# A change to a kernel

A Trainium2 kernel in raw Bass for eight cores. Each change is traced through the code before it is run; then its result is given, and at the end why.

## The inputs

From the reference program:

~~~python
D_MODEL = 1024
BATCH = 4
SEQ = 4096
DEPTH = 1
N_Q_HEADS = 16
N_KV_HEADS = 4
HEAD_DIM = 64
Q_WIDTH = N_Q_HEADS * HEAD_DIM
KV_WIDTH = N_KV_HEADS * HEAD_DIM
WINDOW = 128
BLOCK = 128
GMLP_WIDTH = 1024
GMLP_GROUPS = 8
GMLP_GROUP_DIM = GMLP_WIDTH // GMLP_GROUPS
CHUNK = 128
D_FF = 4 * D_MODEL
LN_EPS = 1e-5
DEEPNORM_ALPHA = (2 * DEPTH) ** 0.25
DEEPNORM_BETA = (8 * DEPTH) ** -0.25
IN_SPLITS = (Q_WIDTH, KV_WIDTH, KV_WIDTH, 2 * GMLP_WIDTH, D_MODEL, D_MODEL)
IN_WIDTH = sum(IN_SPLITS)
kernel_name = "hybrid_swa_gmlp_gated_deepnorm"
def setup_inputs(seed: int = 0) -> dict:
    key = jax.random.key(seed)
    ks = jax.random.split(key, 18)
    f32 = jnp.float32
    L = DEPTH
    def nrm(k, shape, s):
        return jax.random.normal(k, shape, f32) * s
    return {
        "x": jax.random.normal(ks[0], (BATCH, SEQ, D_MODEL), f32),
        "w_in": nrm(ks[1], (L, D_MODEL, IN_WIDTH), D_MODEL ** -0.5),
        "b_in": nrm(ks[2], (L, IN_WIDTH), 0.02),
        "attn_sinks": nrm(ks[3], (L, N_Q_HEADS), 0.5),
        "gmlp_ln_g": 1.0 + nrm(ks[4], (L, GMLP_WIDTH), 0.05),
        "gmlp_ln_b": nrm(ks[5], (L, GMLP_WIDTH), 0.02),
        "gmlp_w_s": nrm(ks[6], (L, GMLP_GROUPS, CHUNK, CHUNK), CHUNK ** -0.5),
        "gmlp_b_s": 1.0 + nrm(ks[7], (L, GMLP_GROUPS, CHUNK), 0.1),
        "w_branch_attn": nrm(ks[8], (L, Q_WIDTH, D_MODEL), Q_WIDTH ** -0.5),
        "w_branch_gmlp": nrm(ks[9], (L, GMLP_WIDTH, D_MODEL), GMLP_WIDTH ** -0.5),
        "w_out": nrm(ks[10], (L, D_MODEL, D_MODEL), DEEPNORM_BETA * D_MODEL ** -0.5),
        "ln1_g": 1.0 + nrm(ks[11], (L, D_MODEL), 0.05),
        "ln1_b": nrm(ks[12], (L, D_MODEL), 0.02),
        "w_up": nrm(ks[13], (L, D_MODEL, D_FF), D_MODEL ** -0.5),
        "w_down": nrm(ks[14], (L, D_FF, D_MODEL), DEEPNORM_BETA * D_FF ** -0.5),
        "ln2_g": 1.0 + nrm(ks[15], (L, D_MODEL), 0.05),
        "ln2_b": nrm(ks[16], (L, D_MODEL), 0.02),
    }
~~~

## The kernel

This version passes the check below. Parts that the changes do not touch are left out, as marked.

~~~python
import contextlib
import numpy as np
import concourse.bass as bass
import concourse.mybir as mybir
from concourse.bass_utils import run_bass_kernel_spmd
F32 = mybir.dt.float32
BF16 = mybir.dt.bfloat16
AF = mybir.ActivationFunctionType
ALU = mybir.AluOpType
AX = mybir.AxisListType
D = 1024
SEQ = 4096
# ... lines 13 to 27 left out
    def wait_ge(self, sem, value):
        if self.met.get(id(sem), 0) < value:
            self.raw.wait_ge(sem, value)
            self.met[id(sem)] = value
def build_program():
# ... lines 33 to 52 left out
    with contextlib.ExitStack() as st:
        def sb(name, shape, dt=F32):
            return st.enter_context(nc.sbuf_tensor(name, list(shape), dt))
        def sems(names):
            return [st.enter_context(nc.semaphore(n)) for n in names.split()]
# ... lines 58 to 69 left out
        scr = sb("scr", [128, 12, 512], F32)
# ... lines 71 to 87 left out
        ps = st.enter_context(nc.psum_tensor("ps", [128, 8, 512], F32))
# ... lines 89 to 119 left out
        rowz, ones1 = scr[0:1, 0:2, :].rearrange("p a n -> p (a n)"), scr[0:1, 2, 0:128]
        def h2(i):
            return scr[:, i:i + 2, :].rearrange("p a n -> p (a n)")
# ... lines 123 to 140 left out
        where = {}
        seven = (0, 1, 2)
        ups = [(q, fi, 0) for q in (0, 1) for fi in range(8)]
        mlp = []
        for q in range(4):
            rest = [("up", q, fi, th) for th in ((1,) if q < 2 else (0, 1)) for fi in range(8) if ("up", q, fi, th) not in mlp]
            mlp += rest[:-8] if q == 3 else rest
            if q in seven:
                nxt = [("up", q + 1, fi, 1 if q == 0 else 0) for fi in range(2)]
                mlp += [("w", q, m, j) for m, j in (
                    (1, 0), (7, 0), (1, 1), (7, 1), (1, 2), (7, 2), (2, 0), (2, 1), (2, 2), (6, 0), (6, 1), (4, 0), (4, 1), (5, 0), (6, 2), (5, 1),
                    (1, 3), (3, 0), (4, 2), (7, 3), (5, 2), (3, 1), (2, 3), (6, 3), (3, 2), (4, 3), (5, 3))]
                mlp += [nxt[0], ("w", q, 3, 3), nxt[1]]
            elif q < 3:
                mlp += [("down", q, blk) for blk in range(NB)]
            else:
# ... lines 157 to 176 stand in the diff
        def t_buf(m, j):
# ... lines 178 to 189 stand in the diff
            "v_warm v_ones1 v_zero v_xc v_wz v_bz v_mh v_vx v_hg v_ws v_id v_on v_Cg v_ng v_n4 v_zt v_zs v_za v_ze v_vl v_s1 v_sg "
            "v_V v_mx v_nm v_dn v_rc v_ab v_mb v_m1 v_mT v_r1 v_os v_oa v_oe v_af v_x1 v_h v_xa v_r2 v_me v_ye v_y1 v_y "
            "v_fs v_fa v_S v_W v_ad v_xw")
        (g_zr, g_or, g_yr, g_on, g_kk, g_kv, g_k0, g_v0, g_bs, g_y, g_ad) = sems("g_zr g_or g_yr g_on g_kk g_kv g_k0 g_v0 g_bs g_y g_ad")
        d_rowz, d_sx, d_sw, d_bcol, d_tri, d_ws, d_id, d_Cg, d_brow, d_mask, d_sink, d_mask0, d_ln, d_bzv, d_xh = sems(
            "d_rowz d_sx d_sw d_bcol d_tri d_ws d_id d_Cg d_brow d_mask d_sink d_mask0 d_ln d_bzv d_xh")
        d_ring = sems(" ".join("d_ring%d" % i for i in range(NSLOT)))
        d_x = [sems(" ".join("d_x%d_%d" % (th, i) for i in range(4))) for th in range(2)]
        d_wz = [sems(" ".join("d_wz%d_%d" % (h, i) for i in range(4))) for h in range(2)]
        d_xr = sems("d_xr0 d_xr1 d_xr2")
        d_y = sems(" ".join("d_y%d" % i for i in range(NB)))
# ... lines 201 to 205 left out
        def _(raw):
# ... lines 207 to 209 left out
            def take(b, sem, value):
                if b in held:
                    pe.wait_ge(*held[b])
                held[b] = (sem, value)
                return b
            def next_bank(n=1):
                if n == 2 and turn[0] % 2:
                    turn[0] += 1
                b = turn[0] % 8
                turn[0] += n
                return b
# ... lines 221 to 232 left out
            def zv_first():
# ... lines 234 to 245 left out
                for th, second in ((0, 0), (1, 0), (0, 1), (1, 1)):
                    for kp in (2 * second, 2 * second + 1):
                        for half in ((1, 0) if th == 0 and kp == 0 else (0, 1)):
# ... lines 249 to 252 left out
                            if kp == 0 and half == 0:
                                pe.wait_ge(a_wz, 1)
# ... lines 255 to 257 left out
                            for b4 in range(4):
                                b = 4 * half + b4
                                if kp % 2 == 0:
                                    take(b, v_zt, n + 4 * half + b4 + 1)
# ... lines 262 to 267 left out
            def zv_block(g, blk):
                b2 = next_bank(2)
                for half in range(2):
                    take(b2 + half, v_zt, 32 + 8 * (g - 1) + blk + 1)
# ... lines 272 to 277 left out
                where["zv", g, blk] = b2
            def zu(g, e, th):
                i = e * 2 + th
                weights(g, ZU + e // 4)
                b = take(i % 6, a_zu, 16 * g + i + 1)
                c0 = e % 4 * 128
                mm8(ps[:, b, :], lambda k: w8(slot(g, ZU + e // 4))[:, k, c0:c0 + 128], lambda k: xp[th][:, k, :]).then_inc(p_zu, 1)
                where["zu", g, i] = b
            def spatial_bias():
                pe.wait_ge(v_ws, 1)
                pe.wait_ge(v_on, 1)
                for half in range(2):
                    take(6 + half, v_Cg, 4 * half + 4)
                    raw.matmul(ps[:, 6 + half, :], lhsT=ones, rhs=wsTb[:, 4 * half:4 * half + 4, :].rearrange("p g t -> p (g t)"),
                               start=True, stop=True).then_inc(p_cb, 1)
            def spatial(g, gi):
                for th in range(2):
                    pe.wait_ge(v_vl, 8 * g + 4 * th + 4)
                    b = take(6 + th, v_s1, 16 * g + gi * 2 + th + 1)
                    for b4 in range(4):
                        ins = raw.matmul(ps[:, b, b4 * 128:(b4 + 1) * 128], lhsT=vln[:, th * 4 + b4, gi * 128:(gi + 1) * 128],
                                         rhs=wsTb[:, gi, :], start=True, stop=True)
                    ins.then_inc(p_sp, 1)
            def key(g, c, part, i):
# ... lines 302 to 305 left out
                b = take((16 + turn_k[0]) % 6, a_k, 4 * (i + 1))
                turn_k[0] += 1
                mm8(ps[:, b, 0:n], lambda k: w8(slot(g, KV))[:, k, c * 128:(c + 1) * 128], lambda k: xp[part][:, k, :]).then_inc(p_k, 1)
                where["k", g, c, part] = b
            def value(g, b0, i):
                n = 1 if b0 == 0 else 2
                b = take((16 + turn_k[0]) % 6, v_V, i + 1)
# ... lines 313 to 319 left out
                where["v", g, b0] = b
            def query(g, e, th, b):
                weights(g, Q + e // 4)
                take(b, a_q, 16 * g + th * 8 + e + 1)
                c0 = e % 4 * 128
                mm8(ps[:, b, :], lambda k: w8(slot(g, Q + e // 4))[:, k, c0:c0 + 128], lambda k: xp[th][:, k, :]).then_inc(p_q, 1)
                where["q", g, e, th] = b
            def gate(g, kind, e, th, b):
                n = (GB if kind == "g_gb" else GA) + e // 2
                weights(g, n)
                take(b, a_g, 32 * g + gate_no(kind, e, th) + 1)
# ... lines 331 to 333 left out
                where[kind, g, e, th] = b
            def branch(g, kind, e, th, b):
                m = gate_no(kind, e, th)
                c0 = e % 2 * 128
                if kind == "b_gb":
                    pe.wait_ge(v_sg, 16 * g + 16)
                    take(b, v_mb, 16 * g + m + 1)
                    w, src = w8(slot(g, GB + e // 2), 2048, 4096), sgT
                else:
                    pe.wait_ge(a_AT, 8 * g + 4 * th + 4)
                    take(b, v_m1, 16 * g + m - 16 + 1)
                    w, src = w8(slot(g, GA + e // 2), 2048, 4096), attnT
                mm8(ps[:, b, :], lambda k: w[:, k, c0:c0 + 128], lambda k: src[:, th, k, :]).then_inc(p_b, 1)
                where[kind, g, e, th] = b
            def dense_unit(g, u, b):
                if u[0] == "q":
                    query(g, u[1], u[2], b)
                elif u[0][0] == "g":
# ... lines 352 to 354 left out
            def scores(g, p):
                th, hk, bb = units[2 * p]
                blk = th * 4 + bb
                pe.wait_ge(a_q, 16 * g + th * 8 + 2 * hk + 2)
                pe.wait_ge(a_k, 24 if g == 0 else 40)
                if g > 0:
                    pe.wait_ge(g_k0, g)
                for i in range(4):
                    take(i, v_mx, 64 * g + 4 * p + 2 + i // 2 * 2)
# ... lines 364 to 372 left out
            def transposes(g, t):
                pe.wait_ge(v_id, 1)
                pe.wait_ge(a_e, 64 * g + 2 * t + 2)
                take(4, a_PT, 32 * g + t + 1)
                PTp = ps[:, 4, :].bitcast(BF16)
                p16 = scr[:, 4 + t % 3, :].bitcast(BF16)[:, 0:768]
# ... lines 379 to 381 left out
            def values(g, t):
                th, hk, bb = units[t]
                blk = th * 4 + bb
                pe.wait_ge(a_PT, 32 * g + t + 1)
                pe.wait_ge(v_V, 5 if g == 0 else 9)
                pe.wait_ge(a_vs, 9 * g + 9)
# ... lines 388 to 391 left out
                take(5, v_ab, 32 * g + t + 1)
                pts = scr[:, 7 + t % 2, :].bitcast(BF16)[:, 0:768].rearrange("p (a i q) -> p a i q", a=2, i=3)
# ... lines 394 to 399 left out
            def turned(g, j):
                pe.wait_ge(v_ab, 32 * g + 4 * j + 4)
                take(4, a_AT, 8 * g + j + 1)
# ... lines 403 to 407 left out
            def out_proj(g, blk):
                th, c0 = blk // 4, blk % 4 * 128
                b2 = next_bank(2)
                pe.wait_ge(v_mT, 16 * g + 8 * th + 8)
                for half in range(2):
                    weights(g, O + half)
                    take(b2 + half, v_r1, 8 * g + blk + 1)
                    ins = mm8(ps[:, b2 + half, :], lambda k: mixT[:, th, k, c0:c0 + 128], lambda k: w8(slot(g, O + half))[:, k, :])
                ins.then_inc(p_o, 1)
                where["o", g, blk] = b2
            def x1_turned(g, blk):
                pe.wait_ge(a_xb, 8 * g + blk + 1)
                b = take(next_bank(), a_xT, 8 * g + blk + 1)
                XT = ps[:, b, :].bitcast(BF16)
                xb = scr[:, 6 + blk % 3, :].bitcast(BF16)
                for e in range(8):
                    ins = raw.transpose(out=XT[:, e * 128:(e + 1) * 128], in_=xb[:, e * 128:(e + 1) * 128], identity=identb[:])
                ins.then_inc(p_x, 1)
                where["x", g, blk] = b
            def up(g, q, fi, th):
                i = up_no[q, fi, th]
# ... lines 429 to 435 stand in the diff
            def down(g, q, blk):
                th, c0 = blk // 4, blk % 4 * 128
                b2 = next_bank(2)
                for half in range(2):
# ... lines 440 to 446 stand in the diff
                                         rhs=wd[:, fi % 4, half * 512:(half + 1) * 512], start=(fi == 0), stop=(fi == 7))
                ins.then_inc(p_dn, 1)
                where["dn", g, q, blk] = b2
            def down_last(g, blk):
                th, c0 = blk // 4, blk % 4 * 128
                b2 = next_bank(2)
                for ip, (n0, n) in enumerate(((0, 512), (512, 256), (768, 128), (896, 128))):
                    b = take((b2 + ip) % 8, v_r2, 8 * g + blk + 1 + ip)
                    for fi in range(8):
                        wd = ring[slot(g, DN[3] + fi // 4) % NSLOT][:, :].rearrange("p (f n) -> p f n", f=4)
                        ins = raw.matmul(ps[:, b, 0:n], lhsT=hid(3, th)[:, fi, c0:c0 + 128],
                                         rhs=wd[:, fi % 4, n0:n0 + n], start=(fi == 0), stop=(fi == 7))
                    ins.then_inc(p_dn, 1)
                    where["dn_last", ip] = b
# ... lines 461 to 471 stand in the diff
                    pe.wait_ge(v_S, ns + 2)
                    pe.wait_ge(v_W, nt + 4)
                    b = take(next_bank(), v_xw, n_xw * g + xw_no[q, 4, j])
# ... lines 475 to 481 stand in the diff
                    pe.wait_ge(v_S, ns + 10)
                    pe.wait_ge(v_W, nt + 6)
                    b = take(next_bank(), v_xw, n_xw * g + xw_no[q, 3, j])
                    lhs, rhs = S2, T2
                elif m == 5:
                    pe.wait_ge(a_t, n_t * g + t_no[q, 6, j])
                    lhs, rhs = h1[:, 0:4], T1
                elif m == 3:
                    pe.wait_ge(v_S, ns + 11)
# ... lines 491 to 497 stand in the diff
                for k in range(4):
                    ins = raw.matmul(ps[:, b, :], lhsT=lhs[:, k, j * 128:(j + 1) * 128], rhs=rhs[:, k, :],
                                     start=(m in (1, 6, 7) and k == 0), stop=(k == 3), skip_group_check=True)
                ins.then_inc(p_w, 1)
                where["w", g, q, m, j] = b
            turn_k = [0]
            n_k, n_v = 0, 0
            for g in range(NG):
                turn_k[0] = 0
                if g == 0:
                    zv_first()
                else:
                    for blk in range(NB):
                        zv_block(g, blk)
                if g == 0:
                    for i in range(13):
                        zu(g, i // 2, i % 2)
                    spatial_bias()
                    zu(g, 6, 1)
                    zu(g, 7, 0)
                    spatial(g, 0)
                    zu(g, 7, 1)
                else:
# ... lines 521 to 528 stand in the diff
                        n_k += 1
                    else:
                        value(g, part, n_v)
                        n_v += 1
                    if gi is not None:
                        spatial(g, gi)
                for e in range(8):
                    query(g, e, 0, (16 + turn_k[0] + e) % 6)
                    if g == 0 and e == 1:
                        spatial(g, 7)
                i = 0
                for p, part in enumerate(steps):
# ... lines 541 to 562 left out
                for u in late:
                    dense_unit(g, u, next_bank())
                for e in range(8):
                    gate(g, "g_ga", e, 1, next_bank())
                    branch(g, "b_ga", e, 1, next_bank())
# ... lines 568 to 571 left out
                for blk in range(4, 8):
                    for u in ups[2 * blk - 8:2 * blk - 6]:
                        up(g, *u)
                    out_proj(g, blk)
                for blk in range(4, 8):
                    x1_turned(g, blk)
                    for u in ups[2 * blk:2 * blk + 2]:
                        up(g, *u)
                for u in mlp:
                    if u[0] == "up":
                        up(g, *u[1:])
                    elif u[0] == "w":
                        seventh(g, *u[1:])
                    elif g == NG - 1 and u[1:] == (3, NB - 1):
# ... lines 586 to 589 left out
        def _(raw):
            act = Once(raw)
            def func(out, in_, f, bias=0.0, scale=1.0):
                return raw.activation(out=out, in_=in_, func=f, bias=bias, scale=scale)
            def z_gelu(g, blk):
# ... lines 595 to 600 left out
                func(zt, zt, AF.Gelu_apprx_tanh).then_inc(a_z, 1)
            def zu(g, e, th):
# ... lines 603 to 605 left out
                func(uT[:, e, th * 512:(th + 1) * 512], ps[:, where["zu", g, e * 2 + th], :], AF.Gelu_apprx_tanh,
                     bias=bcol[:, 8 + e:9 + e]).then_inc(a_zu, 1)
            def key(g, c, part, i):
                act.wait_ge(p_k, i + 1)
                act.wait_ge(v_zt, 32 + 8 * g)
                b = where["k", g, c, part]
                t0, n = {"h": (0, 128), 0: (128, 512), 1: (640, 512)}[part]
                for half in range(2):
# ... lines 614 to 616 left out
                    for pd in (pr, po):
                        func(kdT[pd, hk, t0:t0 + n], ps[pr, b, 0:n], AF.Identity, bias=bcol[pr, 48 + hk:49 + hk]).then_inc(a_k, 1)
            def split(g, b0):
# ... lines 620 to 628 left out
                if b0 + n > lo:
                    func(Vlo[0:64, lo - 1:b0 + n - 1, :, 0:64], Vaug[0:64, lo:b0 + n, :, 0:64], AF.Copy).then_inc(a_vs, 1)
                func(Vhi[64:128, b0:hi, :, 0:64], Vaug[64:128, b0:hi, :, 0:64], AF.Copy).then_inc(a_vs, 1)
            def query(g, e, th):
                act.wait_ge(p_q, 16 * g + th * 8 + e + 1)
                act.wait_ge(v_vl, 8 * g + 8)
                func(qT[:, th, e // 2, :, e % 2, :], ps[:, where["q", g, e, th], :].rearrange("p (s q) -> p s q", s=8), AF.Identity,
                     bias=bcol[:, e:e + 1]).then_inc(a_q, 1)
            def gate(g, kind, e, th):
# ... lines 638 to 642 left out
                func(scr[:, 9 + n % 3, :], ps[:, where[kind, g, e, th], :], AF.Tanh, bias=hgate[:, c:c + 1], scale=0.5).then_inc(a_g, 1)
            def dense_unit(g, u):
                if u[0] == "q":
                    query(g, u[1], u[2])
                elif u[0][0] == "g":
                    gate(g, u[0], u[1], u[2])
            def exps(g, t):
# ... lines 650 to 654 left out
                p16 = scr[:, 4 + t % 3, :].bitcast(BF16)[:, 0:768].rearrange("p (a n) -> p a n", a=2)
                for sub in range(2):
                    func(p16[:, :, sub * 192:(sub + 1) * 192], mv[:, sub], AF.Exp,
                         bias=amx[:, j % 3, 8 + 2 * bb + sub:9 + 2 * bb + sub], scale=0.125).then_inc(a_e, 1)
            def sink_exps(g, j):
                act.wait_ge(g_bs, 8 * g + j + 1)
                func(bes[:, j % 3, 16:32], bes[:, j % 3, 0:16], AF.Exp, scale=-1.0).then_inc(a_bs, 1)
            def transposed(g, t):
# ... lines 663 to 665 left out
                func(scr[:, 7 + t % 2, :].bitcast(BF16)[:, 0:768], ps[:, 4, :].bitcast(BF16)[:, 0:768], AF.Copy).then_inc(a_PT, 1)
            def turned(g, j):
                th, hk, _ = units[4 * j]
                act.wait_ge(p_A, 8 * g + j + 1)
                func(attnT[:, th, 2 * hk:2 * hk + 2, :].rearrange("p c (s q) -> p s c q", s=8),
                     ps[:, 4, :].bitcast(BF16).rearrange("p (s c q) -> p s c q", s=8, c=2), AF.Copy).then_inc(a_AT, 1)
            def x1_cast(g, blk):
                act.wait_ge(v_x1, 8 * g + blk + 1)
                if blk >= 3:
                    act.wait_ge(p_x, 8 * g + blk - 2)
                func(scr[:, 6 + blk % 3, :].bitcast(BF16), x1[:, blk, :], AF.Copy).then_inc(a_xb, 1)
            def x1_turned(g, blk):
                act.wait_ge(p_x, 8 * g + blk + 1)
                c0 = blk % 4 * 128
                func(x1T[:, blk // 4, :, c0:c0 + 128], ps[:, where["x", g, blk], :].bitcast(BF16).rearrange("p (e t) -> p e t", e=8),
                     AF.Copy).then_inc(a_xT, 1)
            def up(g, q, fi, th):
                i = up_no[q, fi, th]
# ... lines 684 to 691 stand in the diff
                if blk >= 2:
                    act.wait_ge(a_s2, 8 * g + blk - 1)
                raw.activation(out=h2(4 + 2 * (blk % 2)), in_=x1[:, blk, :], func=AF.Square, bias=t[:, 1:2], scale=1.0,
                               accum_out=t[:, 2:3]).then_inc(a_s2, 1)
            def row_scaled(g, blk):
                act.wait_ge(v_y1, 8 * g + blk + 1)
                act.wait_ge(g_yr, 8 * g + blk + 1)
                func(x1[:, blk, :], h2(10), AF.Copy, scale=lst[:, blk % 4, 15:16]).then_inc(a_y, 1)
            def kept(g, q, m, j):
                if m == 6:
                    act.wait_ge(v_ad, n_ad * g + ad_no[q, 6, j])
                else:
                    act.wait_ge(p_w, n_w * g + w_no[q, m, j])
                if (q, m, j) == (seven[0], 1, 0):
# ... lines 706 to 709 left out
                elif q != seven[0]:
                    last = (seven[seven.index(q) - 1], 3 if j == 0 else j)
# ... lines 712 to 715 left out
                elif last:
                    act.wait_ge(g_ad, n_ga * g + ga_no[last[0], 0 if m == 6 else 1, last[1]])
                func(t_buf(m, j), ps[:, where["w", g, q, m, j], :], AF.Copy).then_inc(a_t, 1)
# ... lines 719 to 721 left out
            func(ring[0][:, 0:512], stage[1][:, 0:512], AF.Copy).then_inc(a_wz, 1)
            n_k = 0
            for g in range(NG):
# ... lines 725 to 750 left out
                for p, part in enumerate(steps):
# ... lines 752 to 782 left out
                for blk in range(4, 8):
                    for u in ups[2 * blk - 8:2 * blk - 6]:
                        up(g, *u)
# ... lines 786 to 788 left out
                for blk in range(4, 8):
                    for u in ups[2 * blk:2 * blk + 2]:
                        up(g, *u)
# ... lines 792 to 795 left out
                for u in mlp:
                    if u[0] == "up":
                        up(g, *u[1:])
                    elif u[0] == "w":
                        if u[2] in (1, 5, 6):
                            kept(g, *u[1:])
                    elif u[1] == 3 and (g, u[2]) != (NG - 1, NB - 1):
                        row_squares(g, u[2])
                        if u[2] in shared[g]:
                            row_scaled(g, u[2])
        @block.vector
        def _(raw):
# ... lines 808 to 822 left out
            def z_block(g, blk):
                dve.wait_ge(p_zv, 32 + 8 * (g - 1) + blk + 1)
                dve.wait_ge(d_bzv, 16 * g)
                dve.wait_ge(a_s2, 8 * g)
                if blk >= 3:
                    dve.wait_ge(v_vl, 8 * g + blk - 2)
                tt(h2(6 + 2 * (blk % 3)), pair(where["zv", g, blk]), bzv, ALU.add).then_inc(v_zt, 1)
            def z_of(g, blk):
                return zf[blk // 4][:, blk % 4, :] if g == 0 else h2(6 + 2 * (blk % 3))
            def z_stats(g, blk):
                n = 8 * g + blk
                t, zt = lst[:, blk % 4, :], z_of(g, blk)
                dve.wait_ge(a_z, n + 1)
# ... lines 836 to 851 left out
            def spatial(g, gi):
                for th in range(2):
                    i = 16 * g + gi * 2 + th
                    dve.wait_ge(p_sp, i + 1)
                    dve.wait_ge(v_Cg, gi + 1)
                    if i >= 3:
                        dve.wait_ge(v_sg, i - 2)
                    stt(scr[:, i % 3, :].rearrange("p (a t) -> p a t", a=4), ps[:, 6 + th, :].rearrange("p (a t) -> p a t", a=4),
                        bcol[:, 32 + gi:33 + gi], Cg[:, gi, :].unsqueeze(1).broadcast_to([128, 4, 128]), ALU.mult, ALU.add).then_inc(v_s1, 1)
                for th in range(2):
                    i = 16 * g + gi * 2 + th
                    dve.wait_ge(v_s1, i + 1)
                    dve.wait_ge(a_zu, i + 1)
                    tt(sgT[:, th, gi, :], scr[:, i % 3, :], uT[:, gi, th * 512:(th + 1) * 512], ALU.mult).then_inc(v_sg, 1)
            def value(g, b0, i):
                n = 1 if b0 == 0 else 2
                dve.wait_ge(p_v, i + 1)
                dve.wait_ge(d_brow, 16 * g + 16)
                tt(Vaug[:, b0:b0 + n, :, 0:64], ps[:, where["v", g, b0], 0:n * 256].rearrange("p (b h d) -> p b h d", b=n, h=4),
                   brow.rearrange("p (h d) -> p h d", h=4).unsqueeze(1).broadcast_to([128, n, 4, 64]), ALU.add).then_inc(v_V, 1)
            def maxima(g, t):
                th, hk, bb = units[t]
# ... lines 874 to 879 stand in the diff
                dve.wait_ge(v_n4, 1)
                if t >= 2:
                    dve.wait_ge(a_e, 64 * g + 2 * t - 2)
                mx = amx[:, j % 3, :]
                mk = masks[:, 1 if first else 0, :].rearrange("p (s n) -> p s n", s=2)
                mv = h2(2 * (t % 2)).rearrange("p (s r) -> p s r", s=2)[:, :, 0:384].rearrange("p s (a n) -> p s a n", a=2)
                b = 2 * (t % 2)
                for sub in range(2):
                    raw.tensor_tensor_reduce(
                        out=mv[:, sub], in0=ps[:, b:b + 2, sub * 192:(sub + 1) * 192], in1=mk[:, sub].unsqueeze(1).broadcast_to([128, 2, 192]),
                        scale=1.0, scalar=-3.0e38, op0=ALU.add, op1=ALU.max, accum_out=mx[:, 2 * bb + sub:2 * bb + sub + 1]).then_inc(v_mx, 1)
# ... lines 891 to 893 left out
            def normed(g, t):
# ... lines 895 to 899 left out
                dve.wait_ge(a_bs, 8 * g + j + 1)
# ... lines 901 to 908 left out
            def branch(g, kind, e, th):
                m = gate_no(kind, e, th)
                dve.wait_ge(p_b, 32 * g + m + 1)
                dve.wait_ge(a_g, 32 * g + m + 1)
                tg, y = scr[:, 9 + m % 3, :], ps[:, where[kind, g, e, th], :]
# ... lines 914 to 923 left out
            def out_rows(g, blk):
# ... lines 925 to 930 left out
                stt(r1, xres[blk % 3], 2.0 * ALPHA, pair(where["o", g, blk]), ALU.mult, ALU.add).then_inc(v_r1, 1)
# ... lines 932 to 935 left out
                raw.bn_aggr(out=t[:, 12:14], in_=t[:, 0:12]).then_inc(v_oa, 1)
                dve.wait_ge(v_oa, n + 1)
                raw.tensor_scalar(out=t[:, 14:15], in0=t[:, 13:14], scalar1=4.0 * EPS, scalar2=None, op0=ALU.add).then_inc(v_oe, 1)
            def out_affine1(g, blk):
                t, r1 = lst[:, blk % 4, :], h2(2 * (blk % 3))
                dve.wait_ge(d_ln, 16 * (2 * g + 1))
                stt(r1, r1, t[:, 12:13], lnbuf[:, 0, :], ALU.subtract, ALU.mult).then_inc(v_af, 1)
            def out_affine2(g, blk):
                n = 8 * g + blk
                dve.wait_ge(v_af, n + 1)
                dve.wait_ge(g_or, n + 1)
# ... lines 947 to 952 stand in the diff
                    sums_of_h(g, q, fi)
                    sums_of_w(g, q, fi)
# ... lines 955 to 961 stand in the diff
                if fi in (5, 6, 7):
                    ks, n = (slice(0, 2), 0) if fi == 5 else (slice(fi - 4, fi - 3), fi - 5)
                    dve.wait_ge(v_S, ns + 2)
                    tt(h1[:, ks, :], h1[:, ks, :], h1[:, 4 + ks.start:4 + ks.stop, :], ALU.add).then_inc(v_S, 1)
                    dve.wait_ge(v_S, ns + 3 + 3 * n)
                    tt(S2[:, ks, :], h1[:, ks, :], h0[:, ks, :], ALU.subtract).then_inc(v_S, 1)
                    dve.wait_ge(v_S, ns + 4 + 3 * n)
                    tt(S4[:, ks, :], h0[:, 4 + ks.start:4 + ks.stop, :], S2[:, ks, :], ALU.subtract).then_inc(v_S, 1)
            def sums_of_w(g, q, fi):
                nt = 8 * (len(seven) * g + seven.index(q))
                b1, b2 = (ring[(g * NW + DN[q] + i) % NSLOT][:, :].rearrange("p (f n) -> p f n", f=4) for i in range(2))
                for m, half in {2: ((1, 0), (1, 1)), 3: ((3, 0), (3, 1)), 4: ((2, 0),), 5: ((2, 1),), 6: ((4, 0),), 7: ((4, 1),)}.get(fi, ()):
                    if (m, half) == (1, 0):
                        for i in range(2):
                            dve.wait_ge(*loaded(g, DN[q] + i))
                        dve.wait_ge(p_w, n_w * g + w_no[q, 1, 0] - 1)
                    ks = slice(2 * half, 2 * half + 2)
                    if m == 1:
                        tt(T1[:, ks, :], b1[:, ks, 512:1024], b1[:, ks, 0:512], ALU.subtract).then_inc(v_W, 1)
                    elif m == 3:
                        dve.wait_ge(v_W, nt + 2)
                        tt(b1[:, ks, 512:1024], b2[:, ks, 512:1024], b1[:, ks, 512:1024], ALU.subtract).then_inc(v_W, 1)
                    elif m == 2:
                        tt(T2[:, ks, :], b2[:, ks, 512:1024], T1[:, ks, :], ALU.subtract).then_inc(v_W, 1)
                    else:
                        dve.wait_ge(v_W, nt + 6)
                        tt(T4[:, ks, :], b2[:, ks, 0:512], T2[:, ks, :], ALU.subtract).then_inc(v_W, 1)
            def down_half(g, q, blk):
                dve.wait_ge(p_dn, n_dn * g + dn_no[q, blk])
                dve.wait_ge(v_x1, 8 * g + blk + 1)
                if q == 0:
                    stt(x1[:, blk, :], x1[:, blk, :], ALPHA, pair(where["dn", g, q, blk]), ALU.mult, ALU.add).then_inc(v_xa, 1)
                    return
                dve.wait_ge(v_xa, n_xa * g + xa_no[q, blk] - 8)
                tt(x1[:, blk, :], x1[:, blk, :], pair(where["dn", g, q, blk]), ALU.add).then_inc(v_xa, 1)
            def from_seventh(g, q, m, j):
                dve.wait_ge(p_w, n_w * g + w_no[q, m, j])
                bank = ps[:, where["w", g, q, m, j], :]
                if m == 6:
                    dve.wait_ge(a_t, n_t * g + t_no[q, 1, j])
                    tt(bank, bank, t_buf(1, j), ALU.add).then_inc(v_ad, 1)
                    return
                blk, half = {7: (4 + j, 1), 2: (j, 0), 3: (j, 1), 4: (4 + j, 0)}[m]
                row = x1[:, blk, half * 512:half * 512 + 512]
                dve.wait_ge(v_x1, 8 * g + blk + 1)
                if q == 0:
                    stt(row, row, ALPHA, bank, ALU.mult, ALU.add).then_inc(v_xw, 1)
                    return
                before = seven[seven.index(q) - 1]
                if blk >= 4:
                    dve.wait_ge(g_ad, n_ga * g + ga_no[before, half, j])
                else:
                    dve.wait_ge(v_xw, n_xw * g + xw_no[before, m, j])
                tt(row, row, bank, ALU.add).then_inc(v_xw, 1)
            def down_rows(g, blk):
# ... lines 1017 to 1020 left out
                raw.tensor_tensor_reduce(out=r2, in0=r2, in1=pair(where["dn", g, 3, blk]), scale=1.0, scalar=0.0,
# ... lines 1022 to 1024 left out
            def rows_summed(g, blk):
                if seven:
                    dve.wait_ge(v_xw, n_xw * (g + 1))
# ... lines 1028 to 1030 left out
            def row_affine1(g, blk):
                n = 8 * g + blk
                dve.wait_ge(v_me, n + 1)
                dve.wait_ge(d_ln, 16 * (2 * g + 2))
                if blk in shared[g]:
                    dst = h2(10)
                    dve.wait_ge(a_y, sh_no[g][blk] - 1)
                else:
                    dst = x1[:, blk, :]
                    dve.wait_ge(a_s2, n + 1)
                stt(dst, x1[:, blk, :], lst[:, blk % 4, 1:2], lnbuf[:, 0, :], ALU.add, ALU.mult).then_inc(v_y1, 1)
            def row_var(g, blk):
                t = lst[:, blk % 4, :]
                dve.wait_ge(a_s2, 8 * g + blk + 1)
                raw.tensor_scalar(out=t[:, 14:15], in0=t[:, 2:3], scalar1=1.0 / D, scalar2=EPS, op0=ALU.mult, op1=ALU.add).then_inc(v_ye, 1)
            def row_affine2(g, blk):
                n = 8 * g + blk
                dve.wait_ge(v_y1, n + 1)
                dve.wait_ge(g_yr, n + 1)
                stt(x1[:, blk, :], x1[:, blk, :], lst[:, blk % 4, 15:16], lnbuf[:, 1, :], ALU.mult, ALU.add).then_inc(v_y, 1)
            def last_rows(g, blk):
# ... lines 1052 to 1054 left out
                for ip, (c0, w, i0) in enumerate(((0, 512, 0), (512, 256, 2), (768, 128, 3), (896, 128, 4))):
                    dve.wait_ge(p_dn, n_dn * g + dn_no[3, blk] + ip)
                    tt(r2[:, c0:c0 + w], r2[:, c0:c0 + w], ps[:, where["dn_last", ip], 0:w], ALU.add).then_inc(v_r2, 1)
                    dve.wait_ge(v_r2, n + 1 + ip)
                    for i, c1 in enumerate(range(c0, c0 + w, 256), i0):
# ... lines 1060 to 1089 left out
            for g in range(NG):
                if g == 0:
# ... lines 1092 to 1113 left out
                    for gi in range(8):
                        dve.wait_ge(p_cb, gi // 4 + 1)
                        stt(Cg[:, gi, :], ps[:, 6 + gi // 4, (gi % 4) * 128:(gi % 4 + 1) * 128], bcol[:, 40 + gi:41 + gi], Cg[:, gi, :],
                            ALU.mult, ALU.add).then_inc(v_Cg, 1)
                    spatial(g, 0)
                    for kind, _, part, gi in between[0]:
# ... lines 1120 to 1122 left out
                        if gi is not None:
                            spatial(g, gi)
                    spatial(g, 7)
                    dve.wait_ge(d_sink, 16)
                    raw.tensor_scalar(out=negsink[:], in0=sinks[:], scalar1=-1.0, scalar2=None, op0=ALU.mult).then_inc(v_ng, 1)
                    dve.wait_ge(v_ng, 1)
                    raw.tensor_reduce(out=negsk4[:], in_=negsink[:].rearrange("p (h j) -> p h j", h=4), axis=AX.X, op=ALU.min).then_inc(v_n4, 1)
                else:
                    for blk in range(NB):
                        z_block(g, blk)
                        if blk >= 1:
                            z_stats(g, blk - 1)
                        if blk >= 2:
                            z_norm(g, blk - 2)
# ... lines 1137 to 1143 stand in the diff
                            value(g, part, n_v)
                            n_v += 1
                        if gi is not None:
                            spatial(g, gi)
                for p, part in enumerate(steps):
                    if p > 0 and len(steps[p - 1]) > 2:
                        dense_unit(g, steps[p - 1][2])
                    if p < NPAIR:
                        maxima(g, 2 * p)
                        maxima(g, 2 * p + 1)
                    if 0 <= 2 * p - 3 < 32:
# ... lines 1155 to 1168 left out
                for blk in range(4, 8):
                    up(g, *ups[2 * blk - 8])
                    if blk > 4:
                        out_affine1(g, blk - 1)
                    up(g, *ups[2 * blk - 7])
                    if blk > 4:
                        out_affine2(g, blk - 1)
                    out_rows(g, blk)
                up(g, *ups[8])
                out_affine1(g, 7)
                up(g, *ups[9])
                out_affine2(g, 7)
                for u in ups[10:16]:
                    up(g, *u)
                for u in mlp:
# ... lines 1184 to 1196 stand in the diff
                        if blk >= 1 and blk - 1 not in shared[g]:
                            row_var(g, blk - 1)
                            row_affine1(g, blk - 1)
                        if blk in shared[g]:
                            row_affine1(g, blk)
                            row_var(g, blk)
                        if blk >= 2 and blk - 2 not in shared[g]:
                            row_affine2(g, blk - 2)
                if g < NG - 1:
                    row_affine2(g, NB - 2)
                    row_var(g, NB - 1)
                    row_affine1(g, NB - 1)
                    row_affine2(g, NB - 1)
        @block.gpsimd
        def _(raw):
            pool = Once(raw)
            def released(g, n):
# ... lines 1214 to 1228 left out
                if n in (UP[q], UP[q] + 1):
                    return p_up, 64 * g + up_no[q, 4 * (n - UP[q]) + 3, 1] + 1
                if q in seven:
# ... lines 1232 to 1257 left out
            def next_x(g, th):
# ... lines 1259 to 1261 left out
                if th == 0:
                    if 1 in seven:
# ... lines 1264 to 1268 left out
            def added(g, q):
                if q not in seven:
                    return
                for j in range(4):
                    for half, m, kept in ((1, 7, 5), (0, 4, 6)):
                        pool.wait_ge(v_xw, n_xw * g + xw_no[q, m, j])
                        pool.wait_ge(a_t, n_t * g + t_no[q, kept, j])
# ... lines 1276 to 1296 left out
            for g in range(NG):
# ... lines 1298 to 1322 left out
                if g + 1 < NG:
                    pool.wait_ge(p_v, 5)
                    pool.wait_ge(a_k, 24)
# ... lines 1326 to 1364 left out
                for blk in range(NB):
                    y_root(g, blk)
                    if blk in shared[g]:
                        pool.wait_ge(a_y, sh_no[g][blk])
# ... lines 1369 to 1375 left out
        def _(raw):
# ... lines 1377 to 1390 left out
            for g in range(NG):
# ... lines 1392 to 1416 left out
                for blk in range(NB):
# ... lines 1418 to 1424 left out
                    if blk in shared[g]:
# ... lines 1426 to 1435 left out
def kernel(x, w_in, b_in, attn_sinks, gmlp_ln_g, gmlp_ln_b, gmlp_w_s, gmlp_b_s,
# ... lines 1437 to 1461 left out
    for first_blk in range(2):
        m_sub = []
        for sub in range(2):
            kpos, qpos = ki + 64 * sub, qi + 64 * sub + 128
            ok = (qpos - kpos >= 0) & (qpos - kpos < 128) & ((kpos >= 128) | (first_blk == 0))
            m_sub.append(np.where(ok, 0.0, NEG))
# ... lines 1468 to 1485 left out
    shared = {
# ... lines 1487 to 1490 left out
    for c in range(NCORES):
# ... lines 1492 to 1500 left out
        m = dict(shared)
# ... lines 1502 to 1513 left out
~~~

## The check

Each version is built for the chip and then run in the instruction-level simulator with its race detector on. The run must end, and the outputs must be finite and agree with the reference within bounds. A version can fail by a data race, a semaphore race, a deadlock, NaN or inf, wrong values, a read of memory that it has not written, or a refusal by the build. The simulator fills memory that was never written with NaN and refuses most reads of bytes that still belong to an earlier tile.

## Change 1, to the kernel above

~~~diff
--- before.py
+++ after.py
@@ -157,20 +157,30 @@
                 for blk in range(4):
                     mlp += [("down", q, blk)] + rest[-8:][2 * blk:2 * blk + 2]
                 mlp += [("down", q, blk) for blk in range(4, NB)]
-        shared = [(), (5, 6)]
+        shared = [(), ()]
         y_no = [{b: i + 1 for i, b in enumerate(b for b in range(NB) if b not in shared[g])} for g in range(NG)]
         sh_no = [{b: i + 1 for i, b in enumerate(shared[g])} for g in range(NG)]
         ups += [u[1:] for u in mlp if u[0] == "up"]
         up_no = {u: i for i, u in enumerate(ups)}
+        alone = {u for u in ups if True}
+        ha_no, hv_no = ({u: sum((v in alone) == a for v in ups[:i + 1]) for i, u in enumerate(ups)} for a in (True, False))
+        n_ha, n_hv = len(alone), 64 - len(alone)
+        def h_done(engine, g, q, fi, th):
+            if ha_no[q, fi, th]:
+                engine.wait_ge(a_h, n_ha * g + ha_no[q, fi, th])
+            if hv_no[q, fi, th]:
+                engine.wait_ge(v_h, n_hv * g + hv_no[q, fi, th])
         def numbers(names):
             return {u: i + 1 for i, u in enumerate(names)}, len(names)
         products = [u[1:] for u in mlp if u[0] == "w"]
+        taken = ((7, 0), (7, 1), (6, 0), (6, 1), (2, 0), (7, 2), (2, 1), (4, 0), (2, 2), (4, 1), (6, 2), (3, 0), (4, 2), (7, 3), (3, 1),
+                 (2, 3), (6, 3), (3, 2), (4, 3), (3, 3))
         w_no, n_w = numbers(products)
         dn_no, n_dn = numbers([u[1:] for u in mlp if u[0] == "down"])
         xa_no, n_xa = numbers([u[1:] for u in mlp if u[0] == "down" and u[1] < 3])
         t_no, n_t = numbers([u for u in products if u[1] in (1, 6, 5)])
         ad_no, n_ad = numbers([u for u in products if u[1] == 6])
-        xw_no, n_xw = numbers([u for u in products if u[1] in (7, 2, 3, 4)])
+        xw_no, n_xw = numbers([(q, m, j) for q in seven for m, j in taken if m != 6])
         ga_no, n_ga = numbers([(q, c, j) for q in seven for j in range(4) for c in (1, 0)])
         def hid(q, th):
             return xp[0] if (q, th) == (1, 0) else reg3[:, th]
@@ -178,12 +188,12 @@
             return scr[:, {1: j % 3, 6: 3 + j % 3, 5: 6 + j % 3}[m], :]
         between = [[("k", 0, "h", 1), ("k", 0, 0, None), ("k", 1, "h", 2), ("k", 0, 1, None), ("k", 1, 0, 3), ("k", 1, 1, None), ("v", 0, 0, 4),
                     ("v", 0, 1, None), ("v", 0, 3, 5), ("v", 0, 5, None), ("v", 0, 7, 6)],
-                   [("k", 0, 0, None), ("k", 0, 1, 6), ("k", 1, 0, None), ("k", 1, 1, 7), ("v", 0, 1, None), ("v", 0, 3, None), ("v", 0, 5, None),
-                    ("v", 0, 7, None)]]
+                   [("k", 0, 0, None), ("k", 0, 1, 4), ("k", 1, 0, None), ("k", 1, 1, 5), ("v", 0, 1, None), ("v", 0, 3, 6), ("v", 0, 5, None),
+                    ("v", 0, 7, 7)]]
         (p_bias, p_zv, p_zu, p_cb, p_sp, p_k, p_v, p_q, p_g, p_b, p_S, p_T, p_V, p_A, p_o, p_x, p_up, p_dn, p_w) = sems(
             "p_bias p_zv p_zu p_cb p_sp p_k p_v p_q p_g p_b p_S p_T p_V p_A p_o p_x p_up p_dn p_w")
-        (a_wz, a_z, a_zu, a_k, a_vs, a_q, a_g, a_e, a_bs, a_PT, a_AT, a_xb, a_xT, a_sq, a_s2, a_y, a_t) = sems(
-            "a_wz a_z a_zu a_k a_vs a_q a_g a_e a_bs a_PT a_AT a_xb a_xT a_sq a_s2 a_y a_t")
+        (a_wz, a_z, a_zu, a_k, a_vs, a_q, a_g, a_e, a_bs, a_PT, a_AT, a_xb, a_xT, a_sq, a_s2, a_y, a_t, a_h) = sems(
+            "a_wz a_z a_zu a_k a_vs a_q a_g a_e a_bs a_PT a_AT a_xb a_xT a_sq a_s2 a_y a_t a_h")
         (v_warm, v_ones1, v_zero, v_xc, v_wz, v_bz, v_mh, v_vx, v_hg, v_ws, v_id, v_on, v_Cg, v_ng, v_n4, v_zt, v_zs, v_za, v_ze, v_vl, v_s1, v_sg,
          v_V, v_mx, v_nm, v_dn, v_rc, v_ab, v_mb, v_m1, v_mT, v_r1, v_os, v_oa, v_oe, v_af, v_x1, v_h, v_xa, v_r2, v_me, v_ye, v_y1, v_y,
          v_fs, v_fa, v_S, v_W, v_ad, v_xw) = sems(
@@ -429,7 +439,7 @@
                 n = UP[q] + fi // 4
                 weights(g, n)
                 pe.wait_ge(a_xT, 8 * g + 4 * th + 4)
-                b = take(next_bank(), v_h, 64 * g + i + 1)
+                b = take(next_bank(), *((a_sq, 64 * g + i + 1) if (q, fi, th) in alone else (v_h, n_hv * g + hv_no[q, fi, th])))
                 c0 = fi % 4 * 128
                 mm8(ps[:, b, :], lambda k: w8(slot(g, n))[:, k, c0:c0 + 128], lambda k: x1T[:, th, k, :]).then_inc(p_up, 1)
                 where["up", g, i] = b
@@ -440,7 +450,7 @@
                     take(b2 + half, *((v_xa, n_xa * g + xa_no[q, blk]) if q < 3 else (v_r2, 8 * g + blk + 1)))
                 for fi in range(8):
                     weights(g, DN[q] + fi // 4)
-                    pe.wait_ge(v_h, 64 * g + up_no[q, fi, th] + 1)
+                    h_done(pe, g, q, fi, th)
                     wd = ring[slot(g, DN[q] + fi // 4) % NSLOT][:, :].rearrange("p (f n) -> p f n", f=4)
                     for half in range(2):
                         ins = raw.matmul(ps[:, b2 + half, :], lhsT=hid(q, th)[:, fi, c0:c0 + 128],
@@ -461,11 +471,11 @@
             def seventh(g, q, m, j):
                 wd = [ring[slot(g, DN[q] + i) % NSLOT][:, :].rearrange("p (f n) -> p f n", f=4) for i in range(2)]
                 h0, h1 = hid(q, 0), hid(q, 1)
-                nh, ns, nt = 64 * g + 1, 11 * (len(seven) * g + seven.index(q)), 8 * (len(seven) * g + seven.index(q))
+                ns, nt = 11 * (len(seven) * g + seven.index(q)), 8 * (len(seven) * g + seven.index(q))
                 b = where.get(("w", g, q, {2: 1, 5: 6, 3: 6, 4: 7}.get(m, m), j))
                 if m == 1:
                     weights(g, DN[q])
-                    pe.wait_ge(v_h, nh + up_no[q, 3, 0])
+                    h_done(pe, g, q, 3, 0)
                     b = take(next_bank(), v_xw, n_xw * g + xw_no[q, 2, j])
                     lhs, rhs = h0[:, 0:4], wd[0][:, :, 0:512]
                 elif m == 7:
@@ -475,7 +485,7 @@
                     lhs, rhs = S3, wd[0][:, :, 512:1024]
                 elif m == 2:
                     weights(g, DN[q] + 1)
-                    pe.wait_ge(v_h, nh + up_no[q, 7, 0])
+                    h_done(pe, g, q, 7, 0)
                     pe.wait_ge(a_t, n_t * g + t_no[q, 1, j])
                     lhs, rhs = h0[:, 4:8], wd[1][:, :, 0:512]
                 elif m == 6:
@@ -491,7 +501,7 @@
                     pe.wait_ge(a_t, n_t * g + t_no[q, 5, j])
                     lhs, rhs = S4, wd[1][:, :, 512:1024]
                 else:
-                    pe.wait_ge(v_h, nh + up_no[q, 7, 1])
+                    h_done(pe, g, q, 7, 1)
                     pe.wait_ge(v_W, nt + 8)
                     pe.wait_ge(v_xw, n_xw * g + xw_no[q, 7, j])
                     lhs, rhs = h1[:, 4:8], T4
@@ -521,8 +531,8 @@
                     for e in range(8):
                         for th in range(2):
                             zu(g, e, th)
-                        if e >= 2:
-                            spatial(g, e - 2)
+                        if e >= 4:
+                            spatial(g, e - 4)
                 for kind, c, part, gi in between[g > 0]:
                     if kind == "k":
                         key(g, c, part, n_k)
@@ -684,8 +694,14 @@
                 act.wait_ge(p_up, 64 * g + i + 1)
                 act.wait_ge(v_mT, 16 * g + 16)
                 if i >= 3:
-                    act.wait_ge(v_h, 64 * g + i - 2)
-                func(scr[:, 9 + i % 3, :], ps[:, where["up", g, i], :], AF.Square).then_inc(a_sq, 1)
+                    h_done(act, g, *ups[i - 3])
+                sq = scr[:, 9 + i % 3, :]
+                if (q, fi, th) not in alone:
+                    func(sq, ps[:, where["up", g, i], :], AF.Square).then_inc(a_sq, 1)
+                    return
+                func(sq, ps[:, where["up", g, i], :], AF.Relu).then_inc(a_sq, 1)
+                act.wait_ge(a_sq, 64 * g + i + 1)
+                func(hid(q, th)[:, fi, :], sq, AF.Square).then_inc(a_h, 1)
             def row_squares(g, blk):
                 act.wait_ge(v_me, 8 * g + blk + 1)
                 t = lst[:, blk % 4, :]
@@ -874,6 +890,7 @@
                 j = t // 4
                 first = g == 0 and t % 4 == 0 and th == 0
                 dve.wait_ge(p_S, 16 * g + t // 2 + 1)
+                dve.wait_ge(v_sg, 16 * g + 16)
                 dve.wait_ge(d_mask, 16 * g + 16)
                 if g == 0:
                     dve.wait_ge(d_mask0, 16)
@@ -947,6 +964,11 @@
                 stt(x1[:, blk, :], h2(2 * (blk % 3)), lst[:, blk % 4, 15:16], lnbuf[:, 1, :], ALU.mult, ALU.add).then_inc(v_x1, 1)
             def up(g, q, fi, th):
                 i = up_no[q, fi, th]
+                if (q, fi, th) in alone:
+                    if q in seven and th == 1:
+                        sums_of_h(g, q, fi)
+                        sums_of_w(g, q, fi)
+                    return
                 dve.wait_ge(a_sq, 64 * g + i + 1)
                 stt(hid(q, th)[:, fi, :], ps[:, where["up", g, i], :], 0.0, scr[:, 9 + i % 3, :], ALU.is_gt, ALU.mult).then_inc(v_h, 1)
                 if q in seven and th == 1:
@@ -955,7 +977,7 @@
             def sums_of_h(g, q, fi):
                 h0, h1 = hid(q, 0), hid(q, 1)
                 ns = 11 * (len(seven) * g + seven.index(q))
-                dve.wait_ge(v_h, 64 * g + up_no[q, fi, 1] + 1)
+                h_done(dve, g, q, fi, 1)
                 if fi in (1, 3):
                     ks = slice(fi - 1, fi + 1)
                     tt(S3[:, ks, :], h0[:, ks, :], h1[:, ks, :], ALU.subtract).then_inc(v_S, 1)
@@ -1137,7 +1159,7 @@
                     z_stats(g, NB - 1)
                     z_norm(g, NB - 2)
                     z_norm(g, NB - 1)
-                    for gi in range(6):
+                    for gi in range(4):
                         spatial(g, gi)
                     for kind, _, part, gi in between[1]:
                         if kind == "v":
@@ -1184,13 +1206,19 @@
                     if u[0] == "up":
                         up(g, *u[1:])
                     elif u[0] == "w":
-                        if u[2] in (7, 6, 2, 3, 4):
-                            from_seventh(g, *u[1:])
+                        if u[2:] == (3, 0):
+                            for m, j in taken[:-1]:
+                                from_seventh(g, u[1], m, j)
+                        elif u[2:] == (3, 3):
+                            from_seventh(g, u[1], 3, 3)
                     elif u[1] < 3:
                         down_half(g, *u[1:])
                     else:
                         blk = u[2]
                         if g == NG - 1 and blk == NB - 1:
+                            row_var(g, blk - 1)
+                            row_affine1(g, blk - 1)
+                            row_affine2(g, blk - 2)
                             last_rows(g, blk)
                             continue
                         down_rows(g, blk)
~~~

### Trace

1. Hunks, in order.
- Plan: `shared` becomes `[(), ()]`. `alone` holds all 64 ups. `ha_no`, `hv_no`, `h_done` and `taken` are new, and `xw_no` is renumbered from `taken`.
- `between[1]`: spatials 4 to 7 are placed among keys and values. Semaphore `a_h` is added.
- PE `up`: the bank is held by `a_sq`. PE `down` and `seventh`: `v_h` waits become `h_done`.
- PE, g>0: `spatial(g, e - 4)` for e from 4.
- Act `up`: Relu into `scr[9 + i % 3]`, then Square into `hid`, incrementing `a_h`.
- DVE `maxima`: waits `v_sg` 16g+16. DVE `up`: only the sums remain. `sums_of_h` uses `h_done`.
- DVE, g>0: four spatials precede `between[1]`.
- DVE mlp: all `from_seventh` calls run at (3,0), except (3,3). `row_var(6)`, `row_affine1(6)` and `row_affine2(5)` are added before `last_rows`.

2. Counters. `alone` has 64 members, so `ha_no` runs from 1 to 64, `hv_no` is always 0, `n_ha` is 64 and `n_hv` is 0. `h_done` therefore waits only on `a_h` at 64g + index. Act runs `ups[0:16]` and then the ups in mlp order, which is the order that defines `up_no`. Each count names its own up. `v_h` is no longer incremented; every printed wait on it was replaced, or is the `else` arm of a test that is always true.

3. Does the Act pair race with itself? Up 0: Relu writes scr 9 and increments `a_sq` to 1; Act waits 1, and Square reads scr 9. Up 3 reuses scr 9 after `h_done(act, g, *ups[0])`, so `a_h` 1 shows that the read ended. Up 63 waits for up 60. For ups 0 to 2, `act.wait_ge(v_mT, 16 * g + 16)` stands before the write, covering the gates' use of scr 9 to 11. In the next group, the z blocks on DVE write scr 6 to 11 after `p_zv`, which follows PE's downs, and those wait for every `a_h` of q=3. Values: relu(x) squared equals (x>0)·x². Both functions are ordinary ACTIVATEs from PSUM to SBUF and from SBUF to SBUF.

4. PSUM of an up. The bank's only reader is now Relu, and `held[b]` is (`a_sq`, 64g+i+1). Square does not touch the bank, so releasing it at `a_sq` is exact.

5. Could Act overwrite `hid` while DVE still reads the previous q? For q=0, up (1,0,1) writes `reg3[:,1]`. PE issues it after (5,3), and Act waits `p_up`. The Trainium skill's TensorE page states that matmuls complete in program order, so (4,3) and (5,3), readers of h1, have ended. DVE's readers finished earlier: m=3 waited `v_S` ns+11 before that up. (3,3), issued after the up, reads S4, not h1. For q=1, up (2,0,0) writes `reg3[:,0]`, whose q=0 readers are long finished. Ordered.

6. Sums. `sums_of_h(1, 1)` waits `a_h` for (1,1,1); the count covers (1,0,1) and the earlier (1,0,0), (1,1,0) in `xp[0]`. S3's last q=0 reader, (7,3), precedes that up on PE. T1 is guarded by `p_w` at (q,1,0) minus 1. No gap.

7. Does postponing `from_seventh` deadlock? PE's bank order in one q is (1,0) a, (7,0) b, (1,1) c, (7,1) d, (1,2) e, (7,2) f, (6,0) g, (6,1) h, (6,2) a, (1,3) b, (7,3) c, (6,3) d, then two ups on e and f. The sums that PE needs were issued in earlier DVE ups, so they do not lie behind the block.
- Start: DVE takes (7,0), (7,1), (6,0), (6,1). PE reaches (6,1) needing only Act's `a_t` for m=1. (4,0) needs `v_xw` of (7,0), number 1, already given. (5,0) needs `a_t` (6,0), fed by `v_ad` 1.
- Middle: (6,2) needs bank a, `v_xw` (2,0), number 3; `p_w` for it is long past. (5,1) needs `a_t` (6,1), fed by `v_ad` 2. (1,3) needs (4,0), number 6, and (7,3) needs (2,1), number 5. DVE's (6,2) then meets a product PE has already issued.
- End: (5,2) needs `a_t` (6,2); (6,3) needs (4,1), number 8; (4,3) needs (7,3), number 11; (5,3) needs `a_t` (6,3), which needs DVE's (6,3), preceded by (3,1) and (2,3), both earlier on PE. The first next up needs (2,2), number 7. DVE's (3,3), number 16, comes after that up on both engines, and the up does not need it. No cycle.

8. Act's kept order: (1,0), (1,1), (1,2), (6,0), (6,1), (5,0), (6,2), (5,1), (1,3), (5,2), (6,3), (5,3). Kept (6,3) and (5,3) may wait for Pool's `g_ad` of j=0, which needs numbers 1 and 6 and `a_t` of (5,0) and (6,0), all earlier. Some of these lines are left out; none of the printed waits points forward.

9. Numbering. DVE increments `v_xw` exactly in `taken` order without m=6: 16 per q, 48 per group, matching `rows_summed`'s `n_xw * (g + 1)`. `v_ad` keeps j order 0, 1, 2, 3. For q=1, (7,0) waits `g_ad` of q=0; Pool's input there does not depend on q=1. Pool adds half 1 after m=7 while DVE's m=4 writes half 0, so the columns are disjoint.

10. Spatials in group 1. PE: 0 to 3 at e=4 to 7, 4 after the second key, 5 after the fourth, 6 after value 3, 7 after value 7. DVE has the same sequence with values in the same places. Banks 6 and 7 are released by `v_s1`; keys and values take banks 0 to 5. Sixteen `v_sg` increments precede the first `maxima`, whose new wait covers `spatial`'s reads of scr 0 to 2 before `mv` writes scr 0 to 3. It is satisfiable in group 0 too, since `spatial(g, 7)` comes earlier.

11. Rows of the last group. At blk 6 the loop does `row_affine1(5)` and `row_affine2(4)`; the new lines do 6 and 5. `row_affine1(6)` waits `a_s2` 15, from Act's `row_squares(6)`, already satisfiable. `v_y1` stays in block order. Is `row_affine2(1, 6)` called? No printed line does it: `if g < NG - 1` excludes this group. `last_rows` is largely left out, so its handling of row 6 cannot be read and is not counted as a fault.

12. Weighing. The riskiest new access is Act's write of `hid` under the next q, closed by the `p_up` wait behind PE's in-order products; the riskiest new order is DVE's postponed block, closed by the walk in step 7. The residue is the unseen finish of row 6 and any unseen `v_h` wait, either of which would show as a hang. The forecast is a pass.

Verdict before the run: it passes the check (chance of passing: 82 in 100).

### Result

The version deadlocked.

~~~text
DeadlockException: Deadlock detected!
simulate(): machine quiescent with 5 timeline(s) still parked — deadlock:
  Core 0: SP is stuck at I-11665 (EventSemaphore, just before kernel.py:1407): v_y (Sem180) is 16 and must be >= 17. Everything found on this core that adds to it has run; DVE I-11189 (TensorScalarPtr, kernel.py:828) is the last in program order.
  Core 0: ACT is stuck at I-11681 (EventSemaphore, just after kernel.py:710): barrier_Pool_Activation_PE_DVE_SP_release (Sem97) is 0 and must be >= 1. PL I-11690 (EventSemaphore) would add 4, but comes 1 instruction after I-11689, where PL is stuck.
  Core 0: PE is stuck at I-11683 (EventSemaphore, just after kernel.py:467): barrier_Pool_Activation_PE_DVE_SP_release (Sem97) is 0 and must be >= 1. PL I-11690 (EventSemaphore) would add 4, but comes 1 instruction after I-11689, where PL is stuck.
  Core 0: PL is stuck at I-11689 (EventSemaphore, just after kernel.py:1279): barrier_Pool_Activation_PE_DVE_SP_gather (Sem96) is 3 and must be >= 4. SP I-11686 (Drain) would add 1, but comes 11 instructions after I-11665, where SP is stuck.
  Core 0: DVE is stuck at I-11685 (EventSemaphore, just after kernel.py:828): barrier_Pool_Activation_PE_DVE_SP_release (Sem97) is 0 and must be >= 1. PL I-11690 (EventSemaphore) would add 4, but comes 1 instruction after I-11689, where PL is stuck.
~~~

## Trying a fix

Step 11 found the missing `row_affine2(1, 6)` but excused it. Emptying `shared` moved row 6 to `v_y`: group 0 gives 8, rows 0 to 5 give 6, and likely two `last_rows` increments make 16; SP needs 17. The repair must finish row 6 before `last_rows`, keeping `v_y` in row order.

~~~diff
--- before.py
+++ after.py
@@ -1220,4 +1220,5 @@
                             row_affine1(g, blk - 1)
                             row_affine2(g, blk - 2)
+                            row_affine2(g, blk - 1)
                             last_rows(g, blk)
                             continue
~~~

The new call makes increment 15 of `v_y` belong to row 6, so the last row's increments become 16 and 17. Its waits, `v_y1` 15 and `g_yr` 15, follow from `row_affine1(6)` and `row_var(6)` just above, and neither needs `last_rows`. Only DVE adds to `v_y`, so no new ordering is needed. The left-out lines of `last_rows`, and values never compared because of the hang, remain a modest risk. Chance of passing: 90 in 100.

The patched version passed the check.

The run confirms that row 6's missing second affine was the fault and that the outputs agree with the reference; the patched version was not run on a chip. It cures the fault and keeps the whole change, giving up nothing of it. DVE now meets the wait on `g_yr` for row 6 before `last_rows`. The two increments inside `last_rows` were inferred from left-out lines, and the pass fits them.

## Why change 1 failed

The rule is the code's: every increment that SP counts must be issued, and every row needs its final scale and shift. Before the change, Act's `row_scaled` gave rows 5 and 6 of the last group their final scale and incremented `a_y`. It adds no shift. Pool waits for `a_y` next, and the shift presumably stands in the left-out lines after that wait. A chip would hang as well; the Trainium skill's page on debugging hangs lists unsatisfiable semaphore waits. Likely, SP's wait for row 6 was met by block 7's first increment, storing row 6 unfinished.

The trace in hindsight. Step 11 found the place and let it go: "No printed line does it", then "its handling of row 6 cannot be read and is not counted as a fault." It left open that the unread part of `last_rows` might finish row 6.

The printed code speaks against that. In the passing kernel row 6 of the last group is in `shared[g]`: Act scales it in `row_scaled`, writing `x1[:, blk, :]`, and Pool then waits for `a_y`. The diff leaves `last_rows` untouched, so an unconditional finish of row 6 there would have scaled the row twice and spoiled a passing result. The new `y_no` for group 1 has eight entries where it had six, while only one `row_affine2` call was added: one short. The patched version adds the other and passes.

Step 12 carried the same gap into the forecast, as "the unseen finish of row 6", and still chose a pass. The counts in steps 2, 7 and 9 hold: 64 for `a_h`, 16 of `v_xw` per q and 48 per group.

To carry over. When a change moves rows from one engine's path to another, list for every moved row each stage it now needs, and match the number of increments issued with the number waited for. A helper that the change leaves untouched cannot be assumed to do work that another engine did in the passing kernel.
